# A change to a kernel

A Trainium2 kernel in raw Bass. Each change is traced through the code before it is run; then its result is given, and at the end why.

## The inputs

From the reference program:

~~~python
D_MODEL = 1024
BATCH = 1
SEQ = 256
DEPTH = 2
N_HEADS = 8
QK_NOPE_DIM = 128
QK_ROPE_DIM = 64
QK_DIM = QK_NOPE_DIM + QK_ROPE_DIM
V_HEAD_DIM = 128
Q_LORA_RANK = 384
KV_LORA_RANK = 256
ROPE_THETA = 10000.0
Q_BLOCK = 128
POOL_WINDOWS = (2, 4, 8, 16)
N_POOL_GROUPS = 4
POOL_GROUP_DIM = 128
POOL_DIM = N_POOL_GROUPS * POOL_GROUP_DIM
N_BRANCHES = 2
IN_DIM = POOL_DIM + Q_LORA_RANK + KV_LORA_RANK + QK_ROPE_DIM + N_BRANCHES * D_MODEL
SPLIT_POINTS = (POOL_DIM,
                POOL_DIM + Q_LORA_RANK,
                POOL_DIM + Q_LORA_RANK + KV_LORA_RANK,
                POOL_DIM + Q_LORA_RANK + KV_LORA_RANK + QK_ROPE_DIM)
D_FF = 2816
NORM_EPS = 1e-6
kernel_name = "macaron_gated_pool_mla_trunk"
_drawn_inputs = setup_inputs
def setup_inputs(seed: int = 0) -> dict:
    key = jax.random.key(seed)
    ks = jax.random.split(key, 24)
    f32 = jnp.float32
    def w(k, shape, fan_in):
        return jax.random.normal(k, shape, f32) * (fan_in ** -0.5)
    def gain(k, shape):
        return 1.0 + 0.02 * jax.random.normal(k, shape, f32)
    L, D = DEPTH, D_MODEL
    offsets = jax.random.randint(ks[1], (BATCH, 1), 0, 4096, dtype=jnp.int32)
    positions = offsets + jnp.arange(SEQ, dtype=jnp.int32)[None, :]
    return {
        "x": jax.random.normal(ks[0], (BATCH, SEQ, D), f32),
        "positions": positions,
        "norm_ffn1": gain(ks[2], (L, D)),
        "ffn1_up": w(ks[3], (L, D, 2 * D_FF), D),
        "ffn1_down": w(ks[4], (L, D_FF, D), D_FF),
        "norm_mix": gain(ks[5], (L, D)),
        "w_in": w(ks[6], (L, D, IN_DIM), D),
        "b_gate": 0.02 * jax.random.normal(ks[7], (L, N_BRANCHES * D), f32),
        "pool_maps": w(ks[8], (L, N_POOL_GROUPS, POOL_GROUP_DIM, POOL_GROUP_DIM), POOL_GROUP_DIM),
        "pool_scale": 1.0 + 0.1 * jax.random.normal(ks[9], (L, POOL_DIM), f32),
        "w_pool_proj": w(ks[10], (L, POOL_DIM, D), POOL_DIM),
        "q_latent_norm": gain(ks[11], (L, Q_LORA_RANK)),
        "w_uq": w(ks[12], (L, Q_LORA_RANK, N_HEADS * QK_DIM), Q_LORA_RANK),
        "kv_latent_norm": gain(ks[13], (L, KV_LORA_RANK)),
        "w_ukv": w(ks[14], (L, KV_LORA_RANK, N_HEADS * (QK_NOPE_DIM + V_HEAD_DIM)), KV_LORA_RANK),
        "w_attn_proj": w(ks[15], (L, N_HEADS * V_HEAD_DIM, D), N_HEADS * V_HEAD_DIM),
        "w_out": w(ks[16], (L, D, D), D),
        "norm_ffn2": gain(ks[17], (L, D)),
        "ffn2_up": w(ks[18], (L, D, 2 * D_FF), D),
        "ffn2_down": w(ks[19], (L, D_FF, D), D_FF),
        "final_norm": gain(ks[20], (D,)),
    }
def setup_inputs(seed=0):
    import zlib
    import numpy as np
    out = dict(_drawn_inputs(seed))
    spreads = {}
    factors = {'norm_ffn1': 4.667,
     'norm_mix': 4.07,
     'b_gate': 8.0,
     'q_latent_norm': 8.0,
     'kv_latent_norm': 8.0,
     'norm_ffn2': 5.67,
     'final_norm': 2.956}
    for name, (base, spread) in spreads.items():
        noise = np.random.default_rng([zlib.crc32(name.encode()), seed]).standard_normal(out[name].shape)
        drawn = base * np.exp(spread * noise) if base else spread * noise
        out[name] = __import__('jax').numpy.asarray(drawn.astype(out[name].dtype))
    for name, factor in factors.items():
        out[name] = (out[name] * factor).astype(out[name].dtype)
    return out
~~~

## The kernel

This version passes the check below. Parts that the changes do not touch are left out, as marked.

~~~python
import numpy as np
from contextlib import ExitStack
import concourse.bass as bass
from concourse import mybir
F32 = mybir.dt.float32
F32R = mybir.dt.float32r
I32 = mybir.dt.int32
ACT = mybir.ActivationFunctionType
ALU = mybir.AluOpType
AX = mybir.AxisListType
P = 128
S, D, DEPTH = 256, 1024, 2
TB = S // P
KD = D // P
HEADS, NOPE, ROPE, VD = 8, 128, 64, 128
QK = NOPE + ROPE
QR, KVR = 384, 256
# ... lines 18 to 36 left out
PAIRS = HEADS // 2
# ... lines 38 to 43 left out
M_PP = M_PAIR + 2 * PAIRS
# ... lines 45 to 62 left out
ROUND = 1.5 * 2.0 ** 23
TWO_PI = (6.28125, float(np.float32(0.0019350051879882812)), 3.0199159819344e-07)
PI_LOW = float(np.nextafter(np.float32(np.pi), np.float32(0)))
# ... lines 66 to 72 stand in the diff
GU_BANK, TR_BANK = 4, 6
NORM_T_BANK = ((6, 7), (0, 2))
MERGE_T_BANK = ((6, 7), (3, 1))
def shape_constants():
# ... lines 77 to 81 left out
    for g, w in enumerate(WINDOWS):
# ... lines 83 to 87 left out
    half = ROPE // 2
    freq = np.float32(THETA) ** (-np.arange(0, ROPE, 2, dtype=np.float32) / np.float32(ROPE))
    freq = freq.astype(np.float32)
    freq_f = np.tile(freq, 4)[:, None] * np.ones((1, QUAD), np.float32)
# ... lines 92 to 97 left out
class Event:
    def __init__(self, sem, per_layer, first=0):
        self.sem, self.per_layer, self.first = sem, per_layer, first
    def upto(self, layer, n):
        return layer * self.per_layer + (n + self.first)
def trunk(nc, x_in, positions, gains, ffn1_up, ffn1_down, w_in, b_gate, pool_maps, pool_scale,
          w_pool_proj, q_latent_norm, w_uq, kv_latent_norm, w_ukv, w_attn_proj, w_out,
          ffn2_up, ffn2_down, c_ident, c_causal, c_window, c_inv_count, c_rotary, out):
    with ExitStack() as ctx:
        def sb(name, shape, dt=F32):
            return ctx.enter_context(nc.sbuf_tensor(name, shape, dt))
        def sem(name):
            return ctx.enter_context(nc.semaphore(name))
        def event(name, per_layer, first=0):
            return Event(sem(name), per_layer, first)
        x = sb("x", [P, TB, D])
        xs = sb("xs", [P, TB, D])
        raw = sb("raw", [P, RING, GROUP])
        w_hi = sb("w_hi", [P, RING, GROUP], F32R)
        w_lo = sb("w_lo", [P, RING, GROUP], F32R)
        xT = sb("xT", [P, 2, KD, S], F32R)
        pair1 = sb("pair1", [P, 2, KD, S], F32R)
        small_T = sb("small_T", [P, 2, 4 * S], F32R)
        latT = sb("latT", [P, 2, 3 + 3, S], F32R)
        oT = sb("oT", [P, 2, HEADS, S], F32R)
        xp = sb("xp", [P, 2, PG * S], F32R)
        window = sb("window", [P, PG * (S + P)], F32R)
        gates = sb("gates", [P, TB, 2 * D])
        scores = sb("scores", [P, 2, 3 * S])
        ident = sb("ident", [P, P])
        causal = sb("causal", [P, 2 * P])
        inv_count = sb("inv_count", [P, PG, RAMP])
# ... lines 130 to 136 stand in the diff
        psum = ctx.enter_context(nc.psum_tensor("psum", [P, 8, N512], F32))
        silu_sb = scores[:, 0, 0:TB * CH].rearrange("p (t n) -> p t n", t=TB)
        act_sb = scores[:, 1, 0:TB * CH].rearrange("p (t n) -> p t n", t=TB)
        tmp = scores[:, :, :].rearrange("p a n -> p (a n)")[:, 0:PG * S]
        poolT = oT[:, :, 0:PG, :]
        tsum = xs[:, :, :].rearrange("p a n -> p (a n)")
# ... lines 143 to 147 left out
        qlat_s = xs[:, 0, 0:TB * QR].rearrange("p (t n) -> p t n", t=TB)
        kvlat_s = xs[:, 1, 0:TB * 3 * P].rearrange("p (t n) -> p t n", t=TB)
        rot_a = xs[:, 1, 3 * S:3 * S + TB * ROPE].rearrange("p (t n) -> p t n", t=TB)
        rot_b = xs[:, 1, 3 * S + TB * ROPE:3 * S + 2 * TB * ROPE].rearrange("p (t n) -> p t n", t=TB)
        qlT, kvT, krT = latT[:, :, 0:3, :], latT[:, :, 3:5, :], latT[:, :, 5, :]
        turn_t = turn[:, :, QUAD:].rearrange("p c (t n) -> p c t n", t=TB)
        def pair(p, part):
            if (p, part) == (2, VV):
                return oT[:, :, HEADS - 2:HEADS, :]
            buf = (xT, pair1)[p % 2]
            return buf[:, :, 2 * part:2 * part + 2, :]
        NSQ, NMS, NRS = 0, 2, 4
        LSQ, LMS, LRS = 6, 10, 14
# ... lines 161 to 186 left out
        w_hi_done = event("w_hi_done", GROUPS)
        w_lo_done = event("w_lo_done", GROUPS, RING)
        w_used = event("w_used", GROUPS, RING)
# ... lines 190 to 196 stand in the diff
        normed_late = [event(f"normed_late{t}", 3, 1) for t in range(TB)]
        norm_tr = event("norm_tr", 3 * QUARTERS, QUARTERS)
        norm_hi = event("norm_hi", 3 * QUARTERS, QUARTERS)
# ... lines 200 to 223 left out
        krot_step = event("krot_step", 4)
        lat_tr, lat_hi, lat_lo = event("lat_tr", 2 * TB), event("lat_hi", 2 * TB), event("lat_lo", 2 * TB)
        xp_hi, xp_lo = event("xp_hi", TB), event("xp_lo", TB)
        gate_done, gate_biased, gate_sig = event("gate_done", 4), event("gate_biased", 4 * TB), event("gate_sig", 4 * TB)
        pool_done, pool_scaled = event("pool_done", 1), event("pool_scaled", 2)
# ... lines 229 to 234 stand in the diff
        inv_done, prob_done = event("inv_done", PAIRS), event("prob_done", PAIRS)
        prob_tr, prob_hi, prob_lo = event("prob_tr", PAIRS), event("prob_hi", PAIRS), event("prob_lo", PAIRS)
        pv_done, o_hi, o_lo = event("pv_done", PAIRS), event("o_hi", PAIRS), event("o_lo", PAIRS)
# ... lines 238 to 242 left out
        def blk(t):
            return slice(t * P, (t + 1) * P)
        def flat(v, i):
            return v[:, i].rearrange("p a n -> p (a n)")
# ... lines 247 to 257 left out
        def half(h):
            return slice(h * N512, (h + 1) * N512)
        def part_count(p, part):
            return PART_ORDER.index((p, part)) + 1
# ... lines 262 to 287 left out
        def two(v):
            return v.rearrange("p (a n) -> p a n", a=2)
# ... lines 290 to 296 stand in the diff
            return psum[:, b:b + 2, :].rearrange("p b n -> p (b n)")
        def mix_source(m, L):
            def rows(w, a, k, c0, n):
                return w[L, a * P:(a + k) * P, c0:c0 + n].rearrange("(k p) n -> p k n", p=P)
            if m < M_KV:
                return rows(w_in, 4 * (m - M_Q), 4, C_Q, QR)
            if m < M_POOL:
                return rows(w_in, 4 * (m - M_KV), 4, C_KV, KVW)
            if m < M_G0:
                return rows(w_in, 4 * (m - M_POOL), 4, C_POOL, POOL)
            for c, m0 in enumerate((M_G0, M_G1, M_G2, M_G3)):
                if m0 <= m < m0 + 2:
                    return rows(w_in, 4 * (m - m0), 4, C_GATE + c * N512, N512)
            if m == M_MAPS:
                return pool_maps[L].rearrange("g c d -> c g d")
            if m < M_PP:
                p, kv = (m - M_PAIR) // 2, (m - M_PAIR) % 2
                return rows(w_ukv, 0, 2, p * N512, N512) if kv else rows(w_uq, 0, 3, p * 2 * QK, 2 * QK)
            if m < M_AP:
                return rows(w_pool_proj, 0, 4, (m - M_PP) * N512, N512)
# ... lines 317 to 338 left out
        def _(sp):
# ... lines 340 to 363 left out
            def ffn(L, f):
                q0 = f * FFN2_0 // RING
                if L == 0 and f == 0:
                    load_first(0)
                    for t in range(TB):
                        sp.dma_start(x[:, t, half(1)], x_in[0, blk(t), half(1)]).then_inc(x_landed[1][t], 16)
# ... lines 370 to 389 left out
            for t, h in ((0, 0), (0, 1), (1, 1)):
                sp.wait_ge(out_rows[h], t + 1)
                sp.dma_start(out_v[:, t, half(h)], xs[:, t, half(h)]).then_inc(out_landed, 16)
            sp.wait_ge(out_landed, 16 * TB * 2)
        @block.gpsimd
        def _(pool):
            def broadcast(dst, src, landed):
                return pool.dma_start(dst, src.to_broadcast(list(dst.shape))).then_inc(landed, 16)
# ... lines 398 to 400 left out
            def load_tables():
                pool.wait_ge(act_done.sem, act_done.upto(0, 4 * TB))
                pool.dma_start(freq, c_rotary).then_inc(pos_landed, 16)
                for i in range(4):
                    pool.dma_start(pos_f_i[i * HALF:(i + 1) * HALF, :],
                                   positions[0:1, i * QUAD:(i + 1) * QUAD].to_broadcast([HALF, QUAD])).then_inc(pos_landed, 16)
# ... lines 407 to 420 left out
            def rot_op(ins):
                step[0] += 1
                ins.then_inc(rot_step, 1)
                pool.wait_ge(rot_step, step[0])
# ... lines 425 to 431 left out
            def rotary_angles():
# ... lines 433 to 441 left out
                for unit in (1024.0, 1.0):
                    scalar(turns, angle, 1.0 / (2 * np.pi * unit), ALU.mult, ROUND, ALU.add)
                    scalar(turns, turns, -ROUND, ALU.add)
                    for c in TWO_PI:
                        scalar(product, turns, -c * unit, ALU.mult)
                        tensor(angle, product, angle, ALU.add)
                scalar(turn[:, 0, :], angle, QUARTER_TURN, ALU.add)
                scalar(turns, turn[:, 0, :], PI_LOW, ALU.is_gt, -2 * np.pi, ALU.mult)
                tensor(turn[:, 0, :], turn[:, 0, :], turns, ALU.add)
                scalar(turn[:, 0, :], turn[:, 0, :], PI_LOW, ALU.min, -PI_LOW, ALU.max)
                scalar(turn[:, 1, :], angle, PI_LOW, ALU.min, -PI_LOW, ALU.max)
                scalar(turn[:, 2, :], turn[:, 1, :], -1.0, ALU.mult)
                rot_op(pool.tensor_copy(window[:, :], window_f))
            def normalise(L, p):
                row, st = scores[:, p % 2, :], stat2[:, p % 2, :]
# ... lines 457 to 459 left out
                for cols, i, n in ((slice(0, 2 * S), 12, S), (slice(2 * S, 3 * S), 14, P)):
                    v = row[:, cols].rearrange("p (h n) -> p h n", h=2)
# ... lines 462 to 472 stand in the diff
                    pool.wait_ge(normed_late[t].sem, normed_late[t].upto(L, s))
                broadcast(gain[:, :], gains[bass.ds(L * 3 + s + 1, 1), :], gain_landed)
            pool.wait_ge(exponent_set, 2)
            def rest(L):
# ... lines 477 to 481 left out
                broadcast(lat_gain[:, QR:QR + KVR], kv_latent_norm[bass.ds(L, 1), :], latg_landed)
# ... lines 483 to 485 left out
                for i in range(2):
                    pool.wait_ge(lat_ms.sem, lat_ms.upto(L, i + 1))
                    rs = stat[:, LRS + 2 * i:LRS + 2 * i + 2]
# ... lines 489 to 494 stand in the diff
                normalise(L, 1)
                rope(L, 3)
                next_gain(L, 2)
                norm_rsqrt(L, 2)
            def last_rows():
                for t in range(TB):
                    pool.wait_ge(final_x, 2 * t + 1)
                    pool.tensor_tensor(xs[:, t, half(0)], x[:, t, half(0)], gain[:, half(0)],
                                       ALU.mult).then_inc(final_gained, 1)
# ... lines 504 to 516 left out
        def _(act):
# ... lines 518 to 524 left out
            def first_split(k):
                act.wait_ge(first_landed[1][k], 16)
                piece = slice(k * N512, (k + 1) * N512)
                act.activation(w_hi[:, 1, piece], raw[:, 1, piece],
                               ACT.Copy).then_inc(first_hi if k < 3 else w_hi_done.sem, 1)
            def first_norm(h, t):
# ... lines 531 to 534 left out
                act.activation(xT[:, 0, 4 * h:4 * h + 4, blk(t)], first_x(h, t), ACT.Copy).then_inc(norm_hi.sem, 1)
# ... lines 536 to 542 left out
            def begin():
                act.sem_inc(w_hi_done.sem, 1)
                act.wait_ge(gain_turned, 1)
                act.activation(gain_T, psum[:, 1, 0:KD], ACT.Copy).then_inc(gain_kept, 1)
# ... lines 547 to 565 left out
            def high(L, after, n, dst, src, done):
                act.wait_ge(after.sem, after.upto(L, n))
                act.activation(dst, src, ACT.Copy).then_inc(done.sem, 1)
# ... lines 569 to 604 left out
            def plainB(L, f, d):
# ... lines 606 to 609 left out
                act.activation(w_hi[:, 1, B21 * N512:], raw[:, 1, B21 * N512:], ACT.Copy).then_inc(plainB_hi.sem, 1)
            def sumB_half(L, f, d, i):
                cols = slice(2 * i * N512, 2 * (i + 1) * N512)
                act.wait_ge(sumB_step.sem, sumB_step.upto(L, (f * SEVEN + d) * 3 + (1, 3)[i]))
                act.activation(tsum_hi[:, cols], tsum[:, cols], ACT.Copy).then_inc(sumB_hi.sem, 1)
# ... lines 615 to 619 left out
            def ffn(L, f):
# ... lines 621 to 646 left out
                high(L, plainA_hi, f * (SEVEN + 1) + SEVEN + 1, m1, psum[:, 4, :], m1_copied)
# ... lines 648 to 654 left out
                    split(L + 1, 0, 0, None, 1)
                hidden(L, f, j)
            def operands(L, p, which):
# ... lines 658 to 664 stand in the diff
                    part_products(act, L, p, part)
# ... lines 666 to 675 stand in the diff
                st = stat2[:, p % 2, :]
                act.wait_ge(bias_done.sem, bias_done.upto(L, p + 1))
                for i, (cols, bank) in enumerate(zip(ROWS, (6, 6, 7, 7))):
                    n = cols.stop - cols.start
                    src = psum[:, bank, (i % 2) * n:(i % 2 + 1) * n]
                    last = act.activation(row[:, cols], src, ACT.Exp, scale=SCALE,
                                          bias=st[:, 4 + i:5 + i], accum_out=st[:, 8 + i:9 + i])
                last.then_inc(exp_done.sem, 1)
            def probs(L, p):
                high(L, prob_tr, p + 1, small_T[:, 0, 0:3 * S], banks(0)[:, 0:3 * S], prob_hi)
            def heads_out(L, p):
                high(L, pv_done, p + 1, flat(oT[:, :, 2 * p:2 * p + 2, :], 0), psum[:, 0, :], o_hi)
# ... lines 688 to 692 left out
            def latent_squares(L, i):
                done, m, bank, dst, n = ((q_done, M_Q, 4, qlat_s, QR), (kv_done, M_KV, 2, kvlat_s, KVR))[i]
# ... lines 695 to 700 left out
            def latent(L, i):
                for t in range(TB):
                    high(L, lat_tr, 2 * i + t + 1, latT[:, 0, 3 * i:3 * i + 3, blk(t)],
# ... lines 704 to 713 stand in the diff
                latent_squares(L, 0)
                split_mix(L, 4)
                split_mix(L, 5)
# ... lines 717 to 719 left out
                for t in range(TB):
                    products(act, L, xp_done, 0, t, MIX0 + M_POOL + 1)
                    act.activation(xpt[:, 0, t, :], psum[:, 6 + t, :], ACT.Copy, scale=rstd(t)).then_inc(xp_hi.sem, 1)
                split_mix(L, 8)
                if L == 0:
                    act.wait_ge(rot_step, ROT_STEPS)
                    act.activation(turn[:, :, :], turn[:, :, :], ACT.Sin).then_inc(rotary_ready, 1)
# ... lines 727 to 733 left out
                high(L, pool_scaled, 1, flat(poolT, 0), tmp, pool_hi)
# ... lines 735 to 799 left out
            for t in range(TB):
                act.dma_start(x[:, t, half(0)], x_in[0, blk(t), half(0)]).then_inc(x_landed[0][t], 16)
# ... lines 802 to 826 left out
            for t in range(TB):
# ... lines 828 to 835 left out
                act.activation(xs[:, t, half(0)], xs[:, t, half(0)], ACT.Copy, scale=rstd(t)).then_inc(out_rows[0], 1)
            act.wait_ge(out_rows[0], TB)
            act.dma_start(out_v[:, 1, half(0)], xs[:, 1, half(0)]).then_inc(out_landed, 16)
        @block.vector
        def _(dve):
            def mul_add(dst, a, c, b):
                return dve.scalar_tensor_tensor(out=dst, in0=a, scalar=c, in1=b, op0=ALU.mult, op1=ALU.add)
            def times(dst, a, b):
                return dve.tensor_tensor(dst, a, b, ALU.mult)
            def minus(dst, a, b):
                return dve.tensor_tensor(dst, a, b, ALU.subtract)
# ... lines 847 to 856 left out
            def low(L, high_done, n, dst, src, hi, done):
                dve.wait_ge(high_done.sem, high_done.upto(L, n))
                minus(dst, src, hi.bitcast(F32)).then_inc(done.sem, 1)
            def update(L, s, h, t):
                y_ready(dve, L, s, h, t)
                bank = 2 * t + h
                mul_add(x[:, t, half(h)], psum[:, bank, :], 1.0 if s == 2 else 0.5,
                        x[:, t, half(h)]).then_inc(x_ready.sem, 1)
                dve.wait_ge(x_ready.sem, x_ready.upto(L, quarter(s, h, t)))
                times(xs[:, t, half(h)], x[:, t, half(h)], gain[:, half(h)]).then_inc(normed_sem(h, t), 1)
            def normed_sem(h, t):
                return normed_late[t].sem if h else normed.sem
            def mean_squares(L, s):
                for t in range(TB):
                    dve.wait_ge(sq_done.sem, sq_done.upto(L, TB * s + t + 1))
                    dve.tensor_scalar(stat[:, NMS + t:NMS + t + 1], stat[:, NSQ + t:NSQ + t + 1], 1.0 / D, EPS,
                                      ALU.mult, ALU.add).then_inc(ms_done.sem, 1)
# ... lines 874 to 904 left out
            def first_gained(h, t):
                dve.wait_ge(norm_tr.sem, norm_tr.upto(0, quarter(0, h, t)))
                dve.tensor_tensor(first_x(h, t), tr_view(NORM_T_BANK[h][t]),
                                  gain_T[:, 4 * h:4 * h + 4].unsqueeze(2).to_broadcast([P, 4, P]),
                                  ALU.mult).then_inc(normed_sem(h, t), 1)
            def first_mean(h, t):
                c = LSQ + 2 * t + h
                part = stat[:, LMS + t:LMS + t + 1]
                if h:
                    dve.wait_ge(sq_done.sem, sq_done.upto(0, t + 1))
                    dve.wait_ge(first_part, t + 1)
                    mul_add(stat[:, NMS + t:NMS + t + 1], stat[:, c:c + 1], 1.0 / D, part).then_inc(ms_done.sem, 1)
                else:
                    dve.wait_ge(first_sq, t + 1)
                    dve.tensor_scalar(part, stat[:, c:c + 1], 1.0 / D, EPS, ALU.mult, ALU.add).then_inc(first_part, 1)
# ... lines 920 to 955 left out
            def last_rows():
                dve.wait_ge(gain_landed, DEPTH * 3 * 16)
                for t in range(TB):
                    for h in range(2):
# ... lines 960 to 964 left out
                        mul_add(x[:, t, half(h)], psum[:, 2 * t + h, :], 0.5, x[:, t, half(h)]).then_inc(final_x, 1)
# ... lines 966 to 970 left out
            def final_mean(t):
                c, part = LSQ + 2 * t, stat[:, LMS + t:LMS + t + 1]
                dve.wait_ge(final_sq, 2 * t + 1)
                dve.tensor_scalar(part, stat[:, c:c + 1], EPS, None, ALU.add).then_inc(final_part, 1)
                dve.wait_ge(final_sq, 2 * t + 2)
                dve.wait_ge(final_part, t + 1)
                dve.tensor_tensor(stat[:, NMS + t:NMS + t + 1], stat[:, c + 1:c + 2], part, ALU.add).then_inc(final_ms, 1)
            def final_scale(t):
                dve.wait_ge(final_rstd, t + 1)
                dve.scalar_tensor_tensor(out=xs[:, t, half(1)], in0=x[:, t, half(1)], scalar=rstd(t),
                                         in1=gain[:, half(1)], op0=ALU.mult, op1=ALU.mult).then_inc(out_rows[1], 1)
# ... lines 982 to 998 left out
            def hidden_rows(L, f, j, t):
                n = (f * NCH + j) * TB + t + 1
                dve.wait_ge(silu_done.sem, silu_done.upto(L, n))
                dve.scalar_tensor_tensor(out=act_sb[:, t, :], in0=psum[:, gu_bank(j, t), CH:2 * CH], scalar=rstd(t),
                                         in1=silu_sb[:, t, :], op0=ALU.mult, op1=ALU.mult).then_inc(act_done.sem, 1)
# ... lines 1004 to 1016 left out
            def addA(L, f, d):
# ... lines 1018 to 1023 left out
                minus(tile(S3), tile(A11), tile(A21)).then_inc(sumA_step.sem, 1)
                dve.wait_ge(sumA_step.sem, sumA_step.upto(L, n + 1))
                minus(tile(S2), tile(S1), tile(A11)).then_inc(sumA_step.sem, 1)
                dve.wait_ge(sumA_step.sem, sumA_step.upto(L, n + 2))
                minus(tile(S4), tile(A12), tile(S2)).then_inc(sumA_step.sem, 1)
# ... lines 1029 to 1031 left out
            def plainB(L, f, d):
# ... lines 1033 to 1035 left out
                minus(w_lo[:, 1, rest], raw[:, 1, rest], w_hi[:, 1, rest].bitcast(F32)).then_inc(plainB_lo.sem, 1)
# ... lines 1037 to 1043 left out
            def addB_second(L, f, d):
                n = (f * SEVEN + d) * 3
                dve.wait_ge(sumB_step.sem, sumB_step.upto(L, n + 1))
                minus(quad(tsum, T2), quad(raw[:, 1, :], B22), quad(tsum, T1)).then_inc(sumB_step.sem, 1)
                dve.wait_ge(sumB_step.sem, sumB_step.upto(L, n + 2))
                minus(quad(tsum, T4), quad(raw[:, 1, :], B21), quad(tsum, T2)).then_inc(sumB_step.sem, 1)
# ... lines 1050 to 1052 left out
            def sumB_half(L, f, d, i):
                cols = slice(2 * i * N512, 2 * (i + 1) * N512)
                dve.wait_ge(sumB_hi.sem, sumB_hi.upto(L, (f * SEVEN + d) * 2 + i + 1))
                minus(tsum_lo[:, cols], tsum[:, cols], tsum_hi[:, cols].bitcast(F32)).then_inc(sumB_lo.sem, 1)
# ... lines 1057 to 1062 left out
            def into_x(L, f, n, t, h, src, after):
                if after:
                    dve.wait_ge(joined.sem, joined.upto(L, 8 * f + after))
                mul_add(x[:, t, half(h)], src, 0.5, x[:, t, half(h)]).then_inc(joined.sem, 1)
            def join_first(L, f):
# ... lines 1068 to 1070 left out
                dve.tensor_tensor(u2, psum[:, 6, :], m1, ALU.add).then_inc(joined.sem, 1)
                dve.wait_ge(joined.sem, joined.upto(L, 8 * f + 2))
                dve.tensor_tensor(u3, psum[:, 7, :], u2, ALU.add).then_inc(joined.sem, 1)
# ... lines 1074 to 1129 left out
            def latent_norm(L, i):
# ... lines 1131 to 1133 left out
                for t in range(TB):
                    c = LRS + 2 * i + t
                    last = dve.scalar_tensor_tensor(out=dst[:, t, 0:n], in0=psum[:, bank + t, 0:n],
                                                    scalar=stat[:, c:c + 1], in1=lat_gain[:, g0:g0 + n],
                                                    op0=ALU.mult, op1=ALU.mult)
                last.then_inc(lat_normed.sem, 1)
            def latent_mean_squares(L, i):
                n = (QR, KVR)[i]
                dve.wait_ge(lat_sq.sem, lat_sq.upto(L, 2 * i + 2))
                dve.tensor_scalar(stat[:, LMS + 2 * i:LMS + 2 * i + 2], stat[:, LSQ + 2 * i:LSQ + 2 * i + 2],
                                  1.0 / n, EPS, ALU.mult, ALU.add).then_inc(lat_ms.sem, 1)
            def rotate_key(L):
                h = ROPE // 2
                k = kvlat_s[:, :, KVR:KVR + ROPE]
                for t in range(TB):
                    last = dve.tensor_scalar(k[:, t, :], psum[:, 2 + t, KVR:KVR + ROPE], rstd(t), None, ALU.mult)
                last.then_inc(krot_step.sem, 1)
                dve.wait_ge(krot_step.sem, krot_step.upto(L, 1))
                dve.wait_ge(rotary_ready, 1)
                for i in range(2):
                    times(rot_a[:, :, i * h:(i + 1) * h], k[:, :, i * h:(i + 1) * h], turn_t[:, 0, :, :])
                times(rot_b[:, :, 0:h], k[:, :, h:], turn_t[:, 2, :, :])
# ... lines 1156 to 1166 stand in the diff
                        psum[:, (4, 2)[i] + t, 0:3 * P].rearrange("p (k n) -> p k n", k=3),
                        latT[:, 0, 3 * i:3 * i + 3, blk(t)], lat_lo)
            def pool_scale_rows(L, i):
                products(dve, L, pool_done, 0, i, MIX0 + M_MAPS)
                src = banks(6)
                if i == 0:
                    sums, means = (v.rearrange("p (g n) -> p g n", g=PG) for v in (src, tmp))
                    times(means[:, :, 0:RAMP], sums[:, :, 0:RAMP], inv_count[:, :, :])
                    last = times(means[:, :, RAMP:], sums[:, :, RAMP:],
                                 inv_count[:, :, RAMP - 1:RAMP].to_broadcast([P, PG, S - RAMP]))
                else:
                    scale = pscale[:, bass.ds(L, 1), :].rearrange("p l g -> p (l g)")
                    last = dve.tensor_tensor(tmp.rearrange("p (g n) -> p g n", g=PG),
                                             src.rearrange("p (g n) -> p g n", g=PG),
                                             scale.unsqueeze(2).to_broadcast([P, PG, S]), ALU.mult)
                last.then_inc(pool_scaled.sem, 1)
            def pool_low(L, i):
                dst = (poolT, mixT)[i]
                low(L, pool_hi, i + 1, flat(dst, 1), tmp, flat(dst, 0), pool_lo)
            def operands(L, p, which):
# ... lines 1187 to 1194 stand in the diff
                dve.reciprocal(st[:, 12:16], st[:, 8:12]).then_inc(inv_done.sem, 1)
                dve.wait_ge(inv_done.sem, inv_done.upto(L, p + 1))
                for i, cols in enumerate(ROWS):
                    last = dve.tensor_scalar(row[:, cols], row[:, cols], st[:, 12 + i:13 + i], None, ALU.mult)
                last.then_inc(prob_done.sem, 1)
            def maxima(L, p):
# ... lines 1201 to 1204 left out
                for i, (bank, n) in enumerate(((6, S), (6, S), (7, P), (7, P))):
                    src = psum[:, bank, (i % 2) * n:(i % 2 + 1) * n]
                    last = dve.tensor_tensor_reduce(src, src, causal[:, 2 * P - n:], 1.0, LOWEST, ALU.add, ALU.max,
# ... lines 1208 to 1210 left out
                dve.tensor_scalar(st[:, 4:8], st[:, 0:4], -SCALE, None, ALU.mult).then_inc(bias_done.sem, 1)
            def probs(L, p):
                low(L, prob_hi, p + 1, small_T[:, 1, 0:3 * S], banks(0)[:, 0:3 * S], small_T[:, 0, 0:3 * S], prob_lo)
# ... lines 1214 to 1216 left out
            def gate_a(L, n):
                for t in range(TB):
                    g = gates[:, t, n * N512:(n + 1) * N512]
                    products(dve, L, a_done, n, t, MIX0 + M_PP + n)
                    times(g, g, psum[:, 2 + 2 * n + t, :]).then_inc(a_gated.sem, 1)
            def gate_b(L, n):
                for t in range(TB):
# ... lines 1224 to 1228 left out
                    dve.tensor_tensor(xs[:, t, cols], xs[:, t, cols], gates[:, t, cols], ALU.add).then_inc(merged.sem, 1)
# ... lines 1230 to 1232 left out
            def mixer(L):
# ... lines 1234 to 1243 left out
                for t in range(TB):
                    dve.wait_ge(xp_hi.sem, xp_hi.upto(L, t + 1))
                    dve.scalar_tensor_tensor(out=xpt[:, 1, t, :], in0=psum[:, 6 + t, :], scalar=rstd(t),
                                             in1=xpt[:, 0, t, :].bitcast(F32), op0=ALU.mult,
# ... lines 1248 to 1265 left out
                split_mix(L, 15)
                split_mix(L, 16)
                gate(L, 3)
# ... lines 1269 to 1285 stand in the diff
                split_mix(L, 23)
# ... lines 1287 to 1292 stand in the diff
                operands(L, 3, (QRO,))
                scale(L, 2)
                heads_out(L, 1)
                operands(L, 3, (VV,))
# ... lines 1297 to 1331 left out
        def _(pe):
            def passes(dst, a_hi, a_lo, b_hi, b_lo, first, last):
                nc.tensor.matmul(dst, a_hi, b_hi, start=first, stop=False)
                nc.tensor.matmul(dst, a_hi, b_lo, start=False, stop=False)
                return nc.tensor.matmul(dst, a_lo, b_hi, start=False, stop=last)
            def wait(ev, L, n):
                pe.wait_ge(ev.sem, ev.upto(L, n))
# ... lines 1339 to 1358 left out
            def project(w, width, bank, a, stat_T, halves, done=None, before=None, piece=None):
                hi, lo = w
                for t in range(TB):
                    if before is not None:
                        before(t)
                    for k in range(4):
# ... lines 1365 to 1367 left out
                        last = passes(psum[:, bank[t], 0:width], stat_T[:, 0, 4 * a + k, blk(t)],
                                      stat_T[:, 1, 4 * a + k, blk(t)], hi[:, cols], lo[:, cols],
                                      first=(a == 0 and k == 0), last=(a == halves - 1 and k == 3))
# ... lines 1371 to 1429 left out
            def seven(d, which):
                for a, kind, b, bank in which:
                    hi, lo = ((w_hi[:, 1, :], w_lo[:, 1, :]), (tsum_hi, tsum_lo))[kind]
                    tile = slice(a * P, (a + 1) * P)
                    last = passes(psum[:, bank, :], small_T[:, 0, tile], small_T[:, 1, tile], quad(hi, b), quad(lo, b),
                                  first=(isinstance(d, int) and d == 0),
# ... lines 1436 to 1449 left out
            def ffn(L, f):
# ... lines 1451 to 1516 left out
                else:
                    down(L, f, q0 + NCH - 1, 2, NCH - 1, turn_next)
# ... lines 1519 to 1525 stand in the diff
                hi, lo = mix_weights(L, M_PAIR + 2 * p)
                for part, tile0, count in ((QN, 0, 2), (QRO, 2, 1)):
                    free(L, p, part)
                    for i in range(count):
                        for k in range(3):
                            cols = slice(k * QW + (tile0 + i) * P, k * QW + (tile0 + i + 1) * P)
                            last = passes(psum[:, 2 + part, i * S:(i + 1) * S], hi[:, cols], lo[:, cols],
                                          qlT[:, 0, k, :], qlT[:, 1, k, :], first=(k == 0), last=(k == 2))
                    if part == QN:
                        last.then_inc(part_done.sem, 1)
                last.then_inc(w_used.sem, 1)
            def pair_keys(L, p):
                hi, lo = mix_weights(L, M_PAIR + 2 * p + 1)
                free(L, p, KN)
                for i in range(2):
                    for k in range(2):
                        cols = slice(k * N512 + i * 2 * P, k * N512 + i * 2 * P + P)
                        last = passes(psum[:, 2 + KN, i * S:(i + 1) * S], hi[:, cols], lo[:, cols],
                                      kvT[:, 0, k, :], kvT[:, 1, k, :], first=(k == 0), last=(k == 1))
# ... lines 1545 to 1548 left out
                for t in range(TB):
                    for k in range(2):
                        last = passes(psum[:, 2 + VV, t * S:(t + 1) * S].rearrange("p (h n) -> p h n", h=2),
                                      kvT[:, 0, k, blk(t)], kvT[:, 1, k, blk(t)],
                                      values(hi, k), values(lo, k), first=(k == 0), last=(k == 1))
                last.then_inc(w_used.sem, 1)
            def pair_scores(L, p):
                wait(part_lo, L, part_count(p, QRO))
# ... lines 1557 to 1560 left out
                q, qr, k = pair(p, QN), pair(p, QRO), pair(p, KN)
                for t, bank, n in ((1, 6, S), (0, 7, P)):
                    for i in range(2):
# ... lines 1564 to 1571 stand in the diff
                if p:
                    wait(o_lo, L, p)
                row = scores[:, p % 2, :]
                for i in range(2):
                    for dst, src in ((psum[:, 0, i * S:i * S + P], 2 * S + i * P),
                                     (psum[:, 0, i * S + P:(i + 1) * S], i * S),
                                     (psum[:, 1, i * P:(i + 1) * P], i * S + P)):
                        last = nc.tensor.transpose(dst, row[:, src:src + P], ident[:, :])
                last.then_inc(prob_tr.sem, 1)
            def pair_values(L, p):
                wait(prob_lo, L, p + 1)
                wait(part_lo, L, part_count(p, VV))
                v = pair(p, VV)
                for i in range(2):
                    c = slice(i * P, (i + 1) * P)
                    passes(psum[:, 0, i * S:(i + 1) * S], v[:, 0, 0, c], v[:, 1, 0, c],
                           small_T[:, 0, i * S:(i + 1) * S], small_T[:, 1, i * S:(i + 1) * S], first=True, last=False)
                    late = slice(2 * S + i * P, 2 * S + (i + 1) * P)
                    last = passes(psum[:, 0, i * S + P:(i + 1) * S], v[:, 0, 1, c], v[:, 1, 1, c],
                                  small_T[:, 0, late], small_T[:, 1, late], first=False, last=True)
                last.then_inc(pv_done.sem, 1)
            def latent(L, i):
                bank, src = ((4, qlat_s), (2, kvlat_s))[i]
                wait(lat_normed, L, i + 1)
                if i:
                    wait(krot_step, L, 4)
# ... lines 1598 to 1624 left out
            def mixer(L):
# ... lines 1626 to 1634 left out
                pe.wait_ge(rotary_ready, 1)
# ... lines 1636 to 1651 left out
                pair_values(L, 0)
                pair_keys(L, 3)
                turn_probs(L, 1)
# ... lines 1655 to 1661 stand in the diff
                pair_scores(L, 3)
                w = mix_weights(L, M_PP + 1)
                wait(part_lo, L, part_count(3, VV))
# ... lines 1665 to 1675 left out
                wait(o_lo, L, PAIRS)
# ... lines 1677 to 1711 left out
def kernel(**inputs):
# ... lines 1713 to 1716 left out
    rows = [inputs[name][layer] for layer in range(DEPTH) for name in ("norm_ffn1", "norm_mix", "norm_ffn2")]
# ... lines 1718 to 1726 left out
~~~

## The check

Each version is built for the chip and then run in the instruction-level simulator with its race detector on. The run must end, and the outputs must be finite and agree with the reference within bounds. A version can fail by a data race, a semaphore race, a deadlock, NaN or inf, wrong values, a read of memory that it has not written, or a refusal by the build. The simulator fills memory that was never written with NaN and refuses most reads of bytes that still belong to an earlier tile. The race detector takes semaphore waits and drains, with what follows from them, as order. Queue order serves between TensorE's matmuls and transposes, except in the row-tile case below; on another engine it does not order a compute instruction's write after an earlier compute instruction's read, whatever the distance. It also counts as data races, when nothing orders them, two engines on one PSUM bank and 32-partition quadrant, reads included; two matmuls from different row tiles of one tiling mode into one bank and quadrant; and two Pool instructions in which different Q7 cores both read or both write the same 16 partitions, the cores being counted from each operand's start partition. A wait on an engine's compute instruction covers its earlier compute instructions. Most reads of SBUF or PSUM bytes last written under another tensor's name are refused, padding included.

## Change 1, to the kernel above

~~~diff
--- before.py
+++ after.py
@@ -66,7 +66,7 @@
 QUAD = S // 4
 HALF = ROPE // 2
 ROT_STEPS = 4 + TB + 2 * 8 + 7
-TURN_ROWS = (0, 0, 1, 2)
+TURN_ROWS = ((0, 0), (2, 1))
 QN, QRO, KN, VV = range(4)
 PART_ORDER = [(p, part) for p in range(2) for part in (QN, KN, VV, QRO)]
 PART_ORDER += [(2, QN), (2, KN), (2, VV), (2, QRO), (3, QN), (3, KN), (3, QRO), (3, VV)]
@@ -130,7 +130,7 @@
         gain = sb("gain", [P, D])
         lat_gain = sb("lat_gain", [P, QR + KVR])
         hid_sums = sb("hid_sums", [P, 2, S])[:, :, :]
-        rot_f = sb("rot_f", [P, S])
+        rot_f = sb("rot_f", [P, 2, S])
         turn = sb("turn", [P, 3, 2 * QUAD])
         pscale = sb("pscale", [P, DEPTH, PG])
         stat = sb("stat", [P, 32])
@@ -190,7 +190,7 @@
         seen_set = sem("seen_set")
         exponent_set, pos_landed = sem("exponent_set"), sem("pos_landed")
         out_rows = [sem(f"out_rows{h}") for h in range(2)]
-        rot_step, rotary_ready = sem("rot_step"), sem("rotary_ready")
+        rot_step, rotary_ready, turns_doubled = sem("rot_step"), sem("rotary_ready"), sem("turns_doubled")
         QUARTERS = 2 * TB
         x_ready = event("x_ready", 3 * QUARTERS, QUARTERS)
         normed = event("normed", 3 * TB, TB)
@@ -229,6 +229,7 @@
         pool_hi, pool_lo = event("pool_hi", 2), event("pool_lo", 2)
         part_done = event("part_done", 2 * PAIRS)
         rope_in, rope_done = event("rope_in", PAIRS), event("rope_done", PAIRS)
+        rope_cos, rope_sin = event("rope_cos", PAIRS), event("rope_sin", PAIRS)
         part_hi, part_lo = event("part_hi", 4 * PAIRS), event("part_lo", 4 * PAIRS)
         score_done = event("score_done", PAIRS)
         max_done, bias_done, exp_done = event("max_done", PAIRS), event("bias_done", PAIRS), event("exp_done", PAIRS)
@@ -290,7 +291,11 @@
         def gu_group(f, j):
             return f * FFN2_0 + (1 if isinstance(j, int) and j == 0 else 3 * j)
         def rope_rows(p):
-            return xs[:, p % 2, half(1)]
+            rows = xs[:, p % 2, half(1)]
+            return rows[:, 0:S], rows[:, S:2 * S]
+        def stacked(p, i, low):
+            h = i ^ low
+            return pair(p, QRO)[h * ROPE:(h + 1) * ROPE, 0, i, :]
         def part_products(eng, L, p, part):
             products(eng, L, part_done, 2 * p + part // 2, part % 2, MIX0 + M_PAIR + 2 * p + part // 2)
         def banks(b):
@@ -462,11 +467,16 @@
                     last = pool.tensor_tensor(v, v, st[:, i:i + 2].unsqueeze(2).to_broadcast([P, 2, n]), ALU.mult)
                 last.then_inc(prob_done.sem, 1)
             def rope(L, p):
-                both = rope_rows(p).rearrange("p (h n) -> p h n", h=2)
+                q, swapped = rope_rows(p)
                 pool.wait_ge(rope_in.sem, rope_in.upto(L, p + 1))
+                pool.wait_ge(turns_doubled, 16)
+                pool.tensor_tensor(swapped, swapped, rot_f[:, 1, :], ALU.mult).then_inc(rope_sin.sem, 1)
+                pool.wait_ge(rope_cos.sem, rope_cos.upto(L, p + 1))
+                pool.wait_ge(rope_sin.sem, rope_sin.upto(L, p + 1))
+                pool.tensor_tensor(q, q, swapped, ALU.add).then_inc(rope_done.sem, 1)
+            def double_turns():
                 pool.wait_ge(rotary_ready, 2)
-                pool.tensor_tensor(both, both, rot_f[:, :].unsqueeze(1).to_broadcast([P, 2, S]),
-                                   ALU.mult).then_inc(rope_done.sem, 1)
+                pool.dma_start(rot_f[ROPE:P], rot_f[0:ROPE]).then_inc(turns_doubled, 16)
             def next_gain(L, s):
                 pool.wait_ge(normed.sem, normed.upto(L, normed_count(s, TB - 1)))
                 for t in range(TB):
@@ -489,6 +499,8 @@
                     rsqrt(rs, stat[:, LMS + 2 * i:LMS + 2 * i + 2], 2, lat_rstd.sem)
                     pool.wait_ge(lat_rstd.sem, lat_rstd.upto(L, i + 1))
                     pool.tensor_tensor(rs, rs, stat[:, NRS:NRS + TB], ALU.mult).then_inc(lat_scale.sem, 1)
+                if L == 0:
+                    double_turns()
                 rope(L, 0)
                 rope(L, 1)
                 rope(L, 2)
@@ -658,7 +670,10 @@
                 for part in which:
                     src = psum[:, 2 + part, :]
                     if part == QRO:
-                        high(L, rope_done, p + 1, flat(pair(p, part), 0), rope_rows(p), part_hi)
+                        act.wait_ge(rope_done.sem, rope_done.upto(L, p + 1))
+                        for i in range(2):
+                            last = act.activation(stacked(p, i, 0), rope_rows(p)[0][i * ROPE:(i + 1) * ROPE], ACT.Copy)
+                        last.then_inc(part_hi.sem, 1)
                         continue
                     if part == VV and p == 3:
                         act.wait_ge(pv_done.sem, pv_done.upto(L, p - 1))
@@ -666,10 +681,9 @@
                     act.activation(flat(pair(p, part), 0), src, ACT.Copy).then_inc(part_hi.sem, 1)
             def rope_copy(L, p):
                 part_products(act, L, p, QRO)
-                for i in range(2):
-                    for r in range(2):
-                        last = act.activation(rope_rows(p)[r * ROPE:(r + 1) * ROPE, i * S:(i + 1) * S],
-                                              psum[i * ROPE:(i + 1) * ROPE, 2 + QRO, 0:S], ACT.Copy)
+                for i in range(4):
+                    last = act.activation(rope_rows(p)[1][i * HALF:(i + 1) * HALF],
+                                          psum[(i ^ 1) * HALF:((i ^ 1) + 1) * HALF, 2 + QRO, 0:S], ACT.Copy)
                 last.then_inc(rope_in.sem, 1)
             def softmax(L, p):
                 row = scores[:, p % 2, :]
@@ -704,10 +718,11 @@
                          psum[:, (4, 2)[i] + t, 0:3 * P].rearrange("p (k n) -> p k n", k=3), lat_hi)
             def spread_turns():
                 act.wait_ge(rotary_ready, 1)
-                for c, row in enumerate(TURN_ROWS):
-                    for i in range(4):
-                        last = act.activation(rot_f[c * HALF:(c + 1) * HALF, i * QUAD:(i + 1) * QUAD],
-                                              turn[i * HALF:(i + 1) * HALF, row, 0:QUAD], ACT.Copy)
+                for c, rows in enumerate(TURN_ROWS):
+                    for b, row in enumerate(rows):
+                        for i in range(4):
+                            last = act.activation(rot_f[b * HALF:(b + 1) * HALF, c, i * QUAD:(i + 1) * QUAD],
+                                                  turn[i * HALF:(i + 1) * HALF, row, 0:QUAD], ACT.Copy)
                 last.then_inc(rotary_ready, 1)
             def mixer(L):
                 split_mix(L, 3)
@@ -1156,11 +1171,8 @@
                 times(rot_b[:, :, h:], k[:, :, 0:h], turn_t[:, 1, :, :]).then_inc(krot_step.sem, 1)
                 dve.wait_ge(krot_step.sem, krot_step.upto(L, 2))
                 dve.tensor_tensor(k, rot_a, rot_b, ALU.add).then_inc(krot_step.sem, 1)
-                for i in range(2):
-                    c = KVR + ROPE + i * h
-                    last = dve.tensor_tensor(kvlat_s[:, :, c:c + h], rot_a[:, :, (1 - i) * h:(2 - i) * h],
-                                             rot_b[:, :, (1 - i) * h:(2 - i) * h], ALU.add)
-                last.then_inc(krot_step.sem, 1)
+                dve.tensor_tensor(kvlat_s[:, :, KVR + ROPE:KVR + 2 * ROPE], rot_a, rot_b,
+                                  ALU.add).then_inc(krot_step.sem, 1)
             def latent(L, i):
                 for t in range(TB):
                     low(L, lat_hi, 2 * i + t + 1, latT[:, 1, 3 * i:3 * i + 3, blk(t)],
@@ -1187,8 +1199,18 @@
                 for part in which:
                     src = psum[:, 2 + part, :]
                     if part == QRO:
-                        src = rope_rows(p)
+                        dve.wait_ge(part_hi.sem, part_hi.upto(L, part_count(p, part)))
+                        for i in range(2):
+                            last = minus(stacked(p, i, 1), rope_rows(p)[0][i * ROPE:(i + 1) * ROPE],
+                                         stacked(p, i, 0).bitcast(F32))
+                        last.then_inc(part_lo.sem, 1)
+                        continue
                     low(L, part_hi, part_count(p, part), flat(pair(p, part), 1), src, flat(pair(p, part), 0), part_lo)
+            def rope_cosine(L, p):
+                dve.wait_ge(rope_in.sem, rope_in.upto(L, p + 1))
+                if L == 0 and p == 0:
+                    dve.wait_ge(turns_doubled, 16)
+                times(rope_rows(p)[0], psum[:, 2 + QRO, 0:S], rot_f[:, 0, :]).then_inc(rope_cos.sem, 1)
             def scale(L, p):
                 row, st = scores[:, p % 2, :], stat2[:, p % 2, :]
                 dve.wait_ge(exp_done.sem, exp_done.upto(L, p + 1))
@@ -1269,17 +1291,20 @@
                 split_mix(L, 17)
                 operands(L, 0, (QN,))
                 split_mix(L, 18)
+                rope_cosine(L, 0)
                 operands(L, 0, (KN, VV))
                 split_mix(L, 19)
                 operands(L, 0, (QRO,))
                 operands(L, 1, (QN,))
                 split_mix(L, 20)
+                rope_cosine(L, 1)
                 maxima(L, 0)
                 operands(L, 1, (KN, VV, QRO))
                 scale(L, 0)
                 split_mix(L, 21)
                 operands(L, 2, (QN,))
                 split_mix(L, 22)
+                rope_cosine(L, 2)
                 operands(L, 2, (KN, VV))
                 probs(L, 0)
                 maxima(L, 1)
@@ -1287,6 +1312,7 @@
                 operands(L, 2, (QRO,))
                 heads_out(L, 0)
                 operands(L, 3, (QN, KN))
+                rope_cosine(L, 3)
                 split_mix(L, 24)
                 probs(L, 1)
                 maxima(L, 2)
@@ -1519,7 +1545,7 @@
                     turn_norm(L, 2 * f + 1, 0, 1)
             def free(L, p, part):
                 if p and part == QRO:
-                    wait(rope_in, L, p)
+                    wait(rope_cos, L, p)
                 elif p:
                     wait(part_lo, L, part_count(p - 1, part))
             def pair_queries(L, p):
@@ -1564,8 +1590,8 @@
                         dst = psum[:, bank, i * n:(i + 1) * n]
                         passes(dst, q[:, 0, i, blk(t)], q[:, 1, i, blk(t)], k[:, 0, i, 0:n], k[:, 1, i, 0:n],
                                first=True, last=False)
-                        last = passes(dst, qr[:, 0, i, blk(t)], qr[:, 1, i, blk(t)], krT[:, 0, 0:n], krT[:, 1, 0:n],
-                                      first=False, last=True)
+                        for c in range(2):
+                            last = nc.tensor.matmul(dst, qr[:, 0, i, blk(t)], krT[:, c, 0:n], start=False, stop=(c == 1))
                 last.then_inc(score_done.sem, 1)
             def turn_probs(L, p):
                 wait(prob_done, L, p + 1)
@@ -1655,7 +1681,7 @@
                 pair_scores(L, 2)
                 w = mix_weights(L, M_PP)
                 wait(part_lo, L, part_count(3, QN))
-                wait(rope_in, L, PAIRS)
+                wait(rope_cos, L, PAIRS)
                 wait(pool_lo, L, 2)
                 project(w, N512, (2, 3), 0, mixT, 1, a_done, before=lambda t: pair_values(L, 1) if t else None)
                 turn_probs(L, 2)
~~~

### Trace

1. The diff, hunk by hunk.
- `TURN_ROWS` becomes `((0, 0), (2, 1))`. `rot_f` grows to `[P, 2, S]`, 1 KiB more per partition.
- New semaphores: `turns_doubled`, `rope_cos`, `rope_sin`.
- `rope_rows(p)` returns two 256-column halves of `xs[:, p % 2, half(1)]`. `stacked` names 64 partitions of `pair(p, QRO)[:, 0, i, :]`.
- Pool `rope` becomes two ops. `double_turns` DMAs `rot_f[0:64]` to `rot_f[64:128]` at L = 0.
- ACT `operands` QRO copies into `stacked(p, i, 0)`. `rope_copy` writes the swapped half from bank 3. `spread_turns` writes partitions 0 to 63 of both planes.
- DVE `rotate_key` writes the key twice. The QRO low part goes to `stacked(p, i, 1)`. New `rope_cosine` reads bank 3, with four calls.
- PE `free` and the mixer wait on `rope_cos`. The rope scores take two matmuls in place of three.

2. Rotary table. `turn` row 0 is cos, row 1 sin, row 2 minus sin. Plane 0: partitions 0-31 and 32-63 hold cos. Plane 1: partitions 0-31 hold minus sin, 32-63 hold sin. The last of 16 copies raises `rotary_ready` to 2. `double_turns` has `pool.wait_ge(rotary_ready, 2)`, so the DMA reads written bytes. Partitions 64-127 are read by Pool `rope` after `pool.wait_ge(turns_doubled, 16)`, and by DVE after the same wait at L = 0, p = 0. That sequencer wait also stands ahead of every later DVE call. Every byte of `rot_f` has a writer under its own name.

3. Algebra. Bank `2 + QRO` = 3, columns 0:256, holds head 0 in partitions 0-63 and head 1 in 64-127. `rope_copy` gives swapped partitions 0-31 = q2 and 32-63 = q1, and likewise for head 1. The result is q1·cos − q2·sin, then q2·cos + q1·sin, the same convention as `rot_a + rot_b` for the key. For i = 0, `stacked` puts hi at partitions 0-63 and lo at 64-127. For i = 1, hi sits at 64-127 and lo at 0-63. The key is now duplicated over 128 rows, so a K = 128 matmul sums (q_hi + q_lo)·k_c, and c = 0, 1 adds k_hi and k_lo. The product is complete. The hi and lo planes of `krT` are `latT[:, c, 5, :]`, and the `krot_step` count stays 4: scale, times, add, add.

4. Operand legality. `minus(stacked(p, i, 1), rope_rows(p)[0][i*ROPE:...], stacked(p, i, 0))` has two SBUF inputs. For i = 0 both start at partition 0. For i = 1, h = 1 and both start at 64. The Trainium skill, "VectorE: DVE Perf Modes", says the back end refuses such an instruction when the SBUF inputs start at different partitions; these match, and only the output is shifted. `rope_cosine` has one PSUM input and one SBUF input. The Pool ops touch SBUF only, all from partition 0 over 128 partitions, so each Q7 core keeps its own 16. The ACT copies start at partitions 0, 32, 64 and 96.

5. The `xs` halves. ACT writes swapped, Pool multiplies it after `rope_in` ≥ p+1. DVE writes q, and Pool adds after `rope_cos` and `rope_sin` ≥ p+1. ACT reads q after `rope_done`, DVE after `part_hi`. Reuse at p+2: DVE `rope_cosine(L, 2)` writes q of buffer 0, last read by DVE's own `minus` for p = 0. Is that write ordered? It waits on `rope_in` ≥ 3, from ACT `rope_copy(2)`, which follows PE's QRO matmuls for p = 2. Whether those come after `pair_scores(0)`, with its `wait(part_lo, L, part_count(0, QRO))`, depends on PE lines 1636 to 1651, which are left out.

6. Bank 3 against PE. `free` for p ≥ 1 waits on `rope_cos` ≥ p. `rope_cosine` itself waited on `rope_in`, so both readers of bank 3 are done. The mixer's `wait(rope_cos, L, PAIRS)` guards `project(..., (2, 3), ...)` in the same way. ACT and DVE on bank 3 are serialised by `rope_in`.

7. Cycles. A new edge now runs from PE to DVE's queue position. For p = 3, PE's `free(L, 3, QRO)` needs `rope_cosine(2)`, which stands early on DVE, before `probs(L, 0)`. `rope_cosine(L, 3)` stands after `operands(L, 3, (QN, KN))` and before `probs(L, 1)` and `maxima(L, 2)`. It needs `rope_in` ≥ 4 from ACT `rope_copy(3)`. If ACT placed that copy after its softmax(2), a cycle would form through `maxima(L, 2)`. ACT's mixer order is left out. `rope_copy(3)` needs only pair 3's query products, which the DVE `operands(L, 3, (QN,))` already needs, so PE adds no cycle. PE's `wait(rope_cos, L, 4)` precedes `pair_values(L, 1)`; `rope_cosine(3)` on DVE depends on nothing after that point, because `heads_out(L, 0)` needs only `pair_values(0)`.

8. `rope_cosine(L, 0)` at L = 0 waits on `turns_doubled`. Pool reaches `double_turns` after `lat_scale`, which needs `lat_ms` from DVE's earlier latent code. It then needs ACT's `spread_turns`. Pool `rope(L, 0)` made the same `rotary_ready` ≥ 2 wait before the change, but DVE did not block until `operands(L, 0, (QRO,))`. Now DVE blocks before `operands(L, 0, (KN, VV))` and `split_mix(L, 19)`. The position of `spread_turns` and `rope_copy(0)` on ACT is left out. On PE, `pair_queries(0)` uses weight group `M_PAIR`, and the DVE splits before `rope_cosine(0)` reach 18. The QN operand of the same group is consumed on DVE just ahead, so PE's products are available.

9. Pool order. `rope(L, 2)` waits on `rope_cos` ≥ 3, ahead of `normalise(L, 1)`. DVE reaches `rope_cosine(2)` after `scale(L, 0)` and `operands(L, 2, (QN,))`, none of which needs `normalise(1)`. `rope(L, 3)` follows `normalise(L, 1)` and needs `rope_cosine(3)`, which needs no Pool work beyond `rope(2)`. The chain resolves.

10. First write of q per layer. Before the change ACT wrote columns 512:1024 of `xs[:, p % 2]`. Now DVE writes 512:768, but only after `rope_in`, so it inherits whatever ACT's copy had observed. For p = 1 this region holds `kvlat_s` columns 512:768, and `rot_a`/`rot_b` at 768:1024; ACT's earlier order covers them through that inheritance. The writes into `pair(p, QRO)` plane 0 replace QRO slots that alias KN numbering 2:4 of `xT`/`pair1`. ACT's hi write keeps its `rope_done` wait, and DVE's lo write waits on `part_hi`. Plane 1 of those slots is no longer read.

11. The two Pool ops: the second reads `swapped` after `rope_sin` ≥ p+1, which orders the cores. `rope_cos` and `rope_sin` have one producer engine each and count 4 per layer, matching `PAIRS`. `turns_doubled` takes a single DMA.

12. Weighing. No printed line shows a certain fault. The remaining risks are a cycle through ACT's unprinted order at `rope_cosine(3)` and the DVE write-after-read of step 5. The riskiest new access is DVE's read of bank 3 beside ACT and PE, closed by `dve.wait_ge(rope_in.sem, ...)` and `wait(rope_cos, L, p)`. The version is expected to pass.

Verdict before the run: it passes the check (chance of passing: 70 in 100).

### Result

The version passed the check. It also gave the right result on a Trainium2 chip.

## Why change 1 passed

A near version failed with a data race:

~~~text
PsumBankConflict: PSUM bank conflict (core 0): DVE READ(psum) and the earlier Activation READ(psum) both use PSUM bank 3, partitions 0-31, and nothing orders them: the earlier instruction is Activation instruction #195 and engine DVE is only synchronized with Activation instructions through #192.
Prior Instruction I-1113 : ACT Activation out=[dt.float32@xs_set+66304:[[2048, 32], [1, 256]]] in=[dt.float32@psum_set+1536:[[4096, 32], [1, 256]], 0, 1, 0] func=ActivationFunctionType.Copy 
[cut]
~~~

From that version to this one:

~~~diff
--- before.py
+++ after.py
@@ -1208,5 +1208,5 @@
                     low(L, part_hi, part_count(p, part), flat(pair(p, part), 1), src, flat(pair(p, part), 0), part_lo)
             def rope_cosine(L, p):
-                part_products(dve, L, p, QRO)
+                dve.wait_ge(rope_in.sem, rope_in.upto(L, p + 1))
                 if L == 0 and p == 0:
                     dve.wait_ge(turns_doubled, 16)
@@ -1291,12 +1291,12 @@
                 split_mix(L, 17)
                 operands(L, 0, (QN,))
+                split_mix(L, 18)
                 rope_cosine(L, 0)
-                split_mix(L, 18)
                 operands(L, 0, (KN, VV))
                 split_mix(L, 19)
                 operands(L, 0, (QRO,))
                 operands(L, 1, (QN,))
+                split_mix(L, 20)
                 rope_cosine(L, 1)
-                split_mix(L, 20)
                 maxima(L, 0)
                 operands(L, 1, (KN, VV, QRO))
@@ -1304,6 +1304,6 @@
                 split_mix(L, 21)
                 operands(L, 2, (QN,))
+                split_mix(L, 22)
                 rope_cosine(L, 2)
-                split_mix(L, 22)
                 operands(L, 2, (KN, VV))
                 probs(L, 0)
@@ -1312,7 +1312,6 @@
                 operands(L, 2, (QRO,))
                 heads_out(L, 0)
-                operands(L, 3, (QN,))
+                operands(L, 3, (QN, KN))
                 rope_cosine(L, 3)
-                operands(L, 3, (KN,))
                 split_mix(L, 24)
                 probs(L, 1)
@@ -1547,5 +1546,4 @@
             def free(L, p, part):
                 if p and part == QRO:
-                    wait(rope_in, L, p)
                     wait(rope_cos, L, p)
                 elif p:
@@ -1684,5 +1682,4 @@
                 w = mix_weights(L, M_PP)
                 wait(part_lo, L, part_count(3, QN))
-                wait(rope_in, L, PAIRS)
                 wait(rope_cos, L, PAIRS)
                 wait(pool_lo, L, 2)
~~~

The change gives the QRO products in PSUM bank 3 (`2 + QRO`) a second reader. ScalarE's `rope_copy` reads `psum[..., 2 + QRO, 0:S]` in four 32-partition pieces, and VectorE's new `rope_cosine` reads the same columns over all 128 partitions. The Trainium skill, "PSUM — Partial Sum Buffer", states that two engines on one bank and quadrant collide even when both only read, and that colliding reads return wrong data; the check counts this as a race.

The line that keeps it right is `dve.wait_ge(rope_in.sem, rope_in.upto(L, p + 1))`. `rope_in` is raised by the last of the four copies, so VectorE reads after all of them, and after PE's products, which `rope_copy` waited for.

The near version had `part_products(dve, L, p, QRO)` there, which orders VectorE after PE only. Its message names that pair: a DVE read and an earlier Activation read of bank 3, partitions 0-31. I-1113 is a Copy of 32 partitions by 256 columns from `psum_set+1536`, which is 3 × 512: a `rope_copy` piece. VectorE was synchronized only through Activation #192, short of #195. Message and skill agree.

In the kernel before the change, `rope_copy` was the only reader of those QRO products, and PE waited on `rope_in`. Now `wait(rope_cos, L, p)` covers both readers through the chain.

The trace in hindsight. Step 6 decided it: "ACT and DVE on bank 3 are serialised by `rope_in`", the very pair in the near version's message; step 12 ranked it first.

Step 10 is false in "QRO slots that alias KN numbering 2:4": `pair(p, part)` gives `2 * part:2 * part + 2`, so QRO = 1 holds 2:4 and KN = 2 holds 4:6, with no overlap.

Steps 5, 7, 8 and 10 rested on left-out ACT and PE order. The run settles them for this build: no cycle at `rope_cosine(L, 0)` or `rope_cosine(L, 3)`, and no race reported on the reuse of the query half of `xs` at p = 2. For step 5 printed lines already help: `free(L, 2, QN)` waits for `part_lo` at `part_count(1, QN)` = 5, past `part_count(0, QRO)` = 4, and PE's QRO matmuls for p = 2 follow it.

Steps 7 and 8 also infer too much from the QN operand. `part_done` rises after the QN matmuls and ahead of QRO's, so a consumed QN operand does not show that the QRO products are there.

To carry over. When a change adds a second engine that reads a PSUM bank and quadrant another engine already reads, check that something orders the two reads, as here the new reader's wait on the other reader's completion semaphore; a wait on the matmul that filled the bank does not. Then check that the wait guarding the next matmul into that bank covers both readers.
